# A change to a kernel

A Trainium2 kernel in raw Bass. Each change is traced through the code before it is run; then its result is given, and at the end why.

## The inputs

From the reference program:

~~~python
D_MODEL = 1024
BATCH = 1
SEQ = 256
DEPTH = 1
EPS = 1e-5
NEG_INF = -1e30
A_HEADS = 8
A_HEAD_DIM = 64
A_WIDTH = A_HEADS * A_HEAD_DIM
A_PATTERNS = ((128, 1), (512, 4), (2048, 16))
A_QBLOCK = 64
B_HEADS = 8
B_NOPE = 64
B_ROPE = 32
B_V = 64
B_WIDTH = B_HEADS * B_V
Q_LORA = 256
KV_LORA = 128
ROPE_THETA = 10000.0
B_QBLOCK = 128
OFF_QA = 0
OFF_KA = OFF_QA + A_WIDTH
OFF_VA = OFF_KA + A_WIDTH
OFF_CQ = OFF_VA + A_WIDTH
OFF_CKV = OFF_CQ + Q_LORA
OFF_KR = OFF_CKV + KV_LORA
OFF_GA = OFF_KR + B_ROPE
OFF_GB = OFF_GA + D_MODEL
IN_COLS = OFF_GB + D_MODEL
N_EXPERTS = 32
TOP_K = 4
D_EXPERT = D_MODEL
SWIGLU_LIMIT = 7.0
SWIGLU_ALPHA = 1.702
MOE_BLOCK = 256
kernel_name = "hybrid_dilated_mla_moe_encoder"
_drawn_inputs = setup_inputs
def setup_inputs(seed: int = 0) -> dict:
    key = jax.random.key(seed)
    ks = jax.random.split(key, 20)
    n = jax.random.normal
    f = jnp.float32
    return {
        "x": n(ks[0], (BATCH, SEQ, D_MODEL), f),
        "norm1_g": 1.0 + 0.02 * n(ks[1], (DEPTH, D_MODEL), f),
        "w_in": n(ks[2], (DEPTH, D_MODEL, IN_COLS), f) * D_MODEL ** -0.5,
        "q_a_norm_g": 1.0 + 0.02 * n(ks[3], (DEPTH, Q_LORA), f),
        "kv_a_norm_g": 1.0 + 0.02 * n(ks[4], (DEPTH, KV_LORA), f),
        "w_uq": n(ks[5], (DEPTH, Q_LORA, B_HEADS, B_NOPE + B_ROPE), f) * Q_LORA ** -0.5,
        "w_uk": n(ks[6], (DEPTH, KV_LORA, B_HEADS, B_NOPE), f) * KV_LORA ** -0.5,
        "w_uv": n(ks[7], (DEPTH, KV_LORA, B_HEADS, B_V), f) * KV_LORA ** -0.5,
        "w_a_out": n(ks[8], (DEPTH, A_WIDTH, D_MODEL), f) * A_WIDTH ** -0.5,
        "w_b_out": n(ks[9], (DEPTH, B_WIDTH, D_MODEL), f) * B_WIDTH ** -0.5,
        "w_o": n(ks[10], (DEPTH, D_MODEL, D_MODEL), f) * D_MODEL ** -0.5,
        "norm2_g": 1.0 + 0.02 * n(ks[11], (DEPTH, D_MODEL), f),
        "w_router": n(ks[12], (DEPTH, D_MODEL, N_EXPERTS), f) * D_MODEL ** -0.5,
        "b_router": 0.01 * n(ks[13], (DEPTH, N_EXPERTS), f),
        "w_gate_up": n(ks[14], (DEPTH, N_EXPERTS, D_MODEL, 2 * D_EXPERT), f) * D_MODEL ** -0.5,
        "b_gate_up": 0.02 * n(ks[15], (DEPTH, N_EXPERTS, 2 * D_EXPERT), f),
        "w_down": n(ks[16], (DEPTH, N_EXPERTS, D_EXPERT, D_MODEL), f) * D_EXPERT ** -0.5,
        "b_down": 0.02 * n(ks[17], (DEPTH, N_EXPERTS, D_MODEL), f),
        "final_g": 1.0 + 0.02 * n(ks[18], (D_MODEL,), f),
    }
def setup_inputs(seed=0):
    import zlib
    import numpy as np
    out = dict(_drawn_inputs(seed))
    spreads = {}
    factors = {'q_a_norm_g': 8.0,
     'kv_a_norm_g': 5.21,
     'b_gate_up': 5.153,
     'b_down': 24.136,
     'final_g': 24.584,
     'norm2_g': 3.252,
     'b_router': 4.075}
    for name, (base, spread) in spreads.items():
        noise = np.random.default_rng([zlib.crc32(name.encode()), seed]).standard_normal(out[name].shape)
        drawn = base * np.exp(spread * noise) if base else spread * noise
        out[name] = __import__('jax').numpy.asarray(drawn.astype(out[name].dtype))
    for name, factor in factors.items():
        out[name] = (out[name] * factor).astype(out[name].dtype)
    return out
~~~

## The kernel

This version passes the check below. Parts that the changes do not touch are left out, as marked.

~~~python
import math
from contextlib import ExitStack
import numpy as np
import concourse.bass as bass
from concourse import mybir
F32 = mybir.dt.float32
I32 = mybir.dt.int32
ALU = mybir.AluOpType
ACT = mybir.ActivationFunctionType
AX_X = mybir.AxisListType.X
P = 128
D = 1024
SEQ = 256
TT = SEQ // P
KT = D // P
EPS = 1e-5
HEADS = 8
HD = 64
AW = HEADS * HD
NOPE, ROPE = 64, 32
# ... lines 21 to 26 left out
SCALE_B = QK_B ** -0.5
# ... lines 28 to 30 left out
E = 32
# ... lines 32 to 34 left out
CAP = 64
ROUNDS = SEQ // CAP
BANK = 512
SLOT = 2048
RING = 24
LATE = 16
COLS = 20
FRONT = [("latent", 2), ("qk", 4), ("v", 2), ("uq", 1), ("uk", 1), ("uv", 1), ("gates", 8), ("out", 4), ("wo", 4)]
# ... lines 43 to 45 left out
N_FRONT = sum(n for _, n in FRONT)
UP_SLOTS = KT
DOWN_SLOTS = KT // 2
PER_EXPERT = UP_SLOTS + DOWN_SLOTS
PAIR = RING // PER_EXPERT
SPAN = 4
TURNS = E // PAIR
# ... lines 53 to 63 left out
    before = (p[:, None] < p[None, :]).astype(np.float32)
# ... lines 65 to 72 left out
    at, place = 0, {}
# ... lines 74 to 76 left out
    return np.concatenate([a.astype(np.float32) for a in parts.values()], 1), place
def rows_of(w, per):
    k, n = w.shape[0] // P, w.shape[1]
    return w.reshape(k // per, per, P, n).transpose(0, 2, 1, 3).reshape(k // per, P, per * n)
def pack_front(w_in, w_uq, w_uk, w_uv, w_a_out, w_b_out, w_o):
    slots = list(rows_of(w_in[:, OFF_LATENT:OFF_GATES], 4)) + list(rows_of(w_in[:, 0:2 * AW], 2))
    slots += list(rows_of(w_in[:, 2 * AW:3 * AW], 4))
    slots += list(rows_of(w_uq.reshape(Q_RANK, -1), 2)) + [w_uk.reshape(KV_RANK, -1), w_uv.reshape(KV_RANK, -1)]
    for g in range(8):
        slots += list(rows_of(w_in[:, OFF_GATES + g * 2 * P:OFF_GATES + (g + 1) * 2 * P], KT))
    for half in range(2):
        for w in (w_a_out, w_b_out):
            slots += list(rows_of(w[:, half * BANK:(half + 1) * BANK], 4))
    slots += list(rows_of(w_o, 2))
    packed = np.zeros((len(slots), P, SLOT), np.float32)
    for n, a in enumerate(slots):
        packed[n, :, :a.shape[1]] = a
    return packed
def pack_columns(x, *norms):
    packed = np.zeros((P, COLS + KT * SEQ), np.float32)
    at = 0
    for g in norms:
        packed[:, at:at + len(g) // P] = g.reshape(-1, P).T
        at += len(g) // P
    packed[:, COLS:] = x.T.reshape(KT, P, SEQ).transpose(1, 0, 2).reshape(P, -1)
    return packed
def pack_experts(w_gate_up, w_down):
# ... lines 104 to 111 stand in the diff
    with ExitStack() as ctx:
        def sb(name, shape, dt=F32):
            return ctx.enter_context(nc.sbuf_tensor(name, shape, dt))
        def sem(name):
            return ctx.enter_context(nc.semaphore(name))
        ring = sb("ring", [P, RING, SLOT])
# ... lines 118 to 120 left out
        sums = sb("sums", [P, 16])
# ... lines 122 to 133 left out
        flat = ring.rearrange("p s n -> p (s n)")
        def view(area, at, *shape):
            at += late[area][0] * SLOT
# ... lines 137 to 166 left out
        x2 = held(0, TT, D)
# ... lines 168 to 171 left out
        sig, y_e = (held(4096 + n * BANK, BANK) for n in range(2))
        actT, act_v = gate_c, up_c
# ... lines 174 to 176 left out
        gatedT = held(5888, 2, TT, P)
# ... lines 178 to 186 left out
        gf = flat[:, PER_EXPERT * SLOT:PER_EXPERT * SLOT + D]
        final = shaped(flat[:, (PER_EXPERT + 1) * SLOT:(PER_EXPERT + 2) * SLOT], TT, D)
# ... lines 189 to 194 left out
        slots, before, ones, fold = (cst(n) for n in ("slots", "before", "ones", "fold"))
        ps = ctx.enter_context(nc.psum_tensor("ps", [P, 8, BANK], F32))
        GATE, UP, Y, MIX, SUM = 0, 1, 2, 3, 4
# ... lines 198 to 201 left out
        s_bias, s_gf = sem("bias_loaded"), sem("final_g_loaded")
        opened = sem("sums_opened")
        loaded = [sem(f"slot_loaded{s}") for s in range(RING)]
        grouped = [sem(f"group_loaded{g}") for g in range(RING // SPAN)]
        freed = sem("ring_freed")
        squares, power, ms = sem("squares"), sem("power"), sem("mean_squares")
# ... lines 208 to 232 left out
        gT_done, gT_ready, up_done, clamped, sig_ready = (sem(n) for n in ("gatedT_done", "gatedT_ready", "up_done", "clamped", "sig_ready"))
        act_ready, actT_done, actT_ready, y_ready = (sem(n) for n in ("act_ready", "actT_done", "actT_ready", "y_ready"))
        first_banks = sem("first_banks_done")
        clamped2, raised, scattered = sem("clamped_up"), sem("raised"), sem("scattered")
        v_loaded, v_pick, v_gathered, v_xT, v_gTd, v_gT = (sem("over_" + n) for n in (
# ... lines 238 to 245 stand in the diff
        out_rows = out[0].rearrange("(t p) d -> p t d", p=P)
        up_rows = up_units.rearrange("s p n -> p s n")
        down_rows = down_units.rearrange("s p n -> p s n")
        front_rows = front_slots.rearrange("s p n -> p s n")
        def slot(n, *shape):
            return shaped(ring[:, n % LATE, 0:int(np.prod(shape))], *shape)
        def front_loads(at):
            return len(range(at, N_FRONT, LATE)) if at < LATE else 0
# ... lines 254 to 259 left out
        def fine(turn, at):
            return turn in (0, 1, TURNS - 1) or turn == TURNS - 2 and at % 2 == 0
        block = ctx.enter_context(nc.Block())
        @block.sync
        def _(sp):
            widths = {"latent": 4 * LATENT, "uq": 2 * HEADS * QK_B, "uk": HEADS * NOPE, "uv": HEADS * HD}
            front = []
            for name, count in FRONT:
                w = widths.get(name, SLOT)
                for n in range(FIRST[name], FIRST[name] + count):
                    front.append((ring[:, n % LATE, 0:w], front_rows[:, n, 0:w]))
# ... lines 271 to 273 left out
            def latent_half(n, half, signal):
                a, z = half * 2 * LATENT, (half + 1) * 2 * LATENT
                sp.dma_start(front[n][0][:, a:z], front[n][1][:, a:z]).then_inc(signal, 16)
# ... lines 277 to 285 left out
            sp.dma_start(const[:, :], table[:, 0:fixed_width]).then_inc(s_ident, 16)
            for n, (dst, src) in enumerate(front):
# ... lines 288 to 291 left out
                sp.dma_start(dst, src).then_inc(loaded[n % LATE], 16)
                if n == FIRST["qk"]:
                    sp.dma_start(tables, table[:, fixed_width:front_width]).then_inc(s_const, 16)
                if n == FIRST["qk"] + 3:
                    sp.dma_start(bias_tables, table[:, front_width:table_width]).then_inc(s_tab, 16)
# ... lines 297 to 299 left out
            def unit(i, g):
                u, j = divmod(g, PER_EXPERT // SPAN)
                if j < UP_SLOTS // SPAN:
                    return up_rows[:, bass.ds(i * (PAIR * UP_SLOTS // SPAN) + (u * UP_SLOTS // SPAN + j), 1), :]
                return down_rows[:, bass.ds(i * (PAIR * DOWN_SLOTS // SPAN) + (u * DOWN_SLOTS // SPAN + j - UP_SLOTS // SPAN), 1), :]
            def expert_load(i, at):
                g, part = divmod(at, SPAN)
                sp.dma_start(ring[:, at:at + 1, :], unit(i, g)[:, :, part * SLOT:(part + 1) * SLOT]).then_inc(loaded[at], 16)
            def after_front(ats):
                for at in ats:
                    sp.wait_ge(freed, max(range(at, N_FRONT, LATE)) + 1)
                    expert_load(0, at)
            def half_load(i, half, to, signal):
                sp.dma_start(to, unit(i, 0)[:, :, half * F:(half + 1) * F]).then_inc(signal, 16)
# ... lines 314 to 317 left out
            sp.wait_ge(freed, max(range(0, N_FRONT, LATE)) + 1)
# ... lines 319 to 335 left out
            def group_load(i, g):
                sp.wait_ge(freed, i * RING + (N_FRONT - RING + SPAN * (g + 1)))
                sp.dma_start(ring[:, SPAN * g:SPAN * (g + 1), :], unit(i, g)).then_inc(grouped[g], 16)
            def fine_load(i, at):
                sp.wait_ge(freed, i * RING + (N_FRONT - RING + at + 1))
                expert_load(i, at)
            sp.wait_ge(freed, N_FRONT + 1)
            half_load(1, 1, ring[:, 0:1, F:2 * F], loaded[0])
            order = (*range(UP_SLOTS), *range(PER_EXPERT, PER_EXPERT + UP_SLOTS), *range(UP_SLOTS, PER_EXPERT), *range(PER_EXPERT + UP_SLOTS, RING))
            for n in range(1, RING):
                sp.wait_ge(freed, N_FRONT + n + 1)
                expert_load(1, order[n])
            with sp.Fori(2, TURNS - 2) as i:
                for g in range(RING // SPAN):
                    group_load(i, g)
            for at in range(0, RING, 2):
# ... lines 352 to 363 stand in the diff
            sp.wait_ge(over_ready, 1)
            any_over = sp.value_load(over[0:1, ROUNDS * E:ROUNDS * E + 1])
            with sp.If(any_over > 0):
                done = sp.alloc_register("over_done_sp")
                sp.reg_mov(done, 0)
                with sp.Fori(1, ROUNDS) as r:
                    with sp.Fori(0, E) as e:
                        need = sp.value_load(over[0:1, bass.ds(r * E + e, 1)])
                        with sp.If(need > 0):
                            k = sp.snap(done)
                            row, low = sp.snap(e * (UP_SLOTS // SPAN)), sp.snap(e * (DOWN_SLOTS // SPAN))
                            sp.reg_add(done, done, 1)
                            sp.wait_ge(scattered, k + 1)
                            for j in range(UP_SLOTS // SPAN):
                                sp.dma_start(ring[:, SPAN * j:SPAN * (j + 1), :], up_rows[:, bass.ds(row + j, 1), :]).then_inc(v_loaded, 16)
                            for j in range(DOWN_SLOTS // SPAN):
                                at = UP_SLOTS + SPAN * j
# ... lines 381 to 390 stand in the diff
            pool.memset(eps[:, :], -0.5).then_inc(zeroed, 1)
            pool.memset(all_ones, 1.0).then_inc(ones_set, 1)
            pool.wait_ge(zeroed, 1)
            for t in range(TT):
                pool.wait_ge(ms, t + 1)
                pool.tensor_tensor(sums[:, 2 + t:3 + t], sums[:, 2 + t:3 + t], eps[:, 0:1], ALU.pow).then_inc(power, 1)
            pool.wait_ge(ms, 3)
            pool.tensor_tensor(sums[:, 8:12], sums[:, 8:12], eps[:, 0:4], ALU.pow).then_inc(power, 1)
            steps = 0
            def turn(rows, a, b, heads):
                nonlocal steps
                half = ROPE // 2
# ... lines 403 to 406 left out
                pool.tensor_tensor(a, rows, c, ALU.mult).then_inc(pool_step, 1)
                pool.tensor_tensor(b, rows, s, ALU.mult).then_inc(pool_step, 1)
                steps += 2
                pool.wait_ge(pool_step, steps)
                if heads:
                    pool.tensor_tensor(rows[:, :, :, 0:half], a[:, :, :, 0:half], b[:, :, :, half:ROPE], ALU.add)
                    return pool.tensor_tensor(rows[:, :, :, half:ROPE], a[:, :, :, half:ROPE], b[:, :, :, 0:half], ALU.add)
                pool.tensor_tensor(rows[:, :, 0:half], a[:, :, 0:half], b[:, :, half:ROPE], ALU.add)
                return pool.tensor_tensor(rows[:, :, half:ROPE], a[:, :, half:ROPE], b[:, :, 0:half], ALU.add)
# ... lines 416 to 422 left out
            for k in range(HEADS):
                if k >= 2:
                    pool.wait_ge(max_ready, k - 1)
                pool.tensor_scalar(bias_a[:, k % 2, :], dist, -2.0 ** (-8.0 * (k + 1) / HEADS), None, ALU.mult).then_inc(pool_step, 1)
# ... lines 427 to 432 left out
            pool.memset(y_e, 0.0).then_inc(cleared, 1)
# ... lines 434 to 436 left out
            for n in range(2 * TT):
                t = n % TT
                pool.wait_ge(ms, 4 + n)
                pool.tensor_tensor(sums[:, 2 + t:3 + t], sums[:, 2 + t:3 + t], eps[:, 0:1], ALU.pow).then_inc(power, 1)
# ... lines 441 to 444 left out
        def _(act):
            act.wait_ge(zeroed, 1)
            act.activation(warm[:, 0:1], eps[:, 0:1], ACT.Square)
            for t in range(TT):
                act.wait_ge(s_x[t], 16)
                act.activation(squared[:, t, 0:BANK], xrow[:, t, 0:BANK], ACT.Square, scale=D ** -0.5,
                               accum_out=sums[:, 12 + 2 * t:13 + 2 * t]).then_inc(squares, 1)
            for t in range(TT):
                act.wait_ge(freed, through("latent"))
                act.activation(cn[:, t, 0:Q_RANK], ps[:, 4 + t, 0:Q_RANK], ACT.Square, accum_out=sums[:, 4 + t:5 + t])
                act.activation(cn[:, t, Q_RANK:], ps[:, 4 + t, Q_RANK:Q_RANK + KV_RANK], ACT.Square,
                               accum_out=sums[:, 6 + t:7 + t]).then_inc(lat_sq, 1)
# ... lines 457 to 460 left out
            def exps(k):
                act.wait_ge(max_ready, k + 1)
                for t in range(TT):
                    src, scale = (probs[:, k % 2, t, :], 1.0) if k < HEADS else (ps[:, k % 2, t * SEQ:(t + 1) * SEQ], SCALE_B)
                    last = act.activation(probs[:, k % 2, t, :], src, ACT.Exp, bias=soft[:, k % 2, t:t + 1], scale=scale,
                                          accum_out=soft[:, k % 2, 2 + t:3 + t])
                last.then_inc(exp_done, 1)
            def take_probsT(k):
                act.wait_ge(pT_ps, k + 1)
                act.activation(probsT[:, k % 2], ps[:, 2 + k % 2, :].rearrange("p (a b) -> p a b", a=TT), ACT.Copy).then_inc(pT_ready, 1)
# ... lines 471 to 476 left out
            for p in range(HEADS // 2):
# ... lines 478 to 482 left out
                if p < 2:
                    act.wait_ge(*((uq_half, 1), (freed, through("uq")))[p])
                    act.activation(qb[:, p, 0:5 * QK_B], ps[:, 6, 0:5 * QK_B], ACT.Copy)
                    act.activation(qb[:, p, 5 * QK_B:], ps[:, 7, 0:3 * QK_B], ACT.Copy).then_inc(qb_ready, 1)
# ... lines 487 to 494 left out
            for p in range(HEADS // 2):
                act.wait_ge(bT_ps, 2 * p + 1)
                act.activation(qTb[0:QK_B, 2 * p:2 * p + 2, :], ps[0:QK_B, 4 + (2 * p + 2) % 4, :].rearrange("p (a b) -> p a b", a=2),
                               ACT.Copy).then_inc(bq_ready, 1)
# ... lines 499 to 504 left out
            for q in range(4):
                act.dma_start(up_bias[q * E:(q + 1) * E, :], b_gate_up[0][:, q * BANK:(q + 1) * BANK]).then_inc(s_bias, 16)
            act.wait_ge(freed, through("gates"))
            act.dma_start(x2, x_rows).then_inc(s_xagain, 16)
            act.wait_ge(cleared, 1)
            for n in range(2):
                act.dma_start(y_e[n * CAP:n * CAP + E, :], b_down[0][:, n * BANK:(n + 1) * BANK]).then_inc(down_bias_in, 16)
# ... lines 512 to 514 left out
            def x2_square(t, n):
                act.wait_ge(x2_ready, (1, 2, 3, 5)[2 * t + n])
                act.activation(ps[:, SUM + 2 * t + n, :], x2[:, t, n * BANK:(n + 1) * BANK], ACT.Square, scale=D ** -0.5,
                               accum_out=sums[:, 4 + 2 * t + n:5 + 2 * t + n]).then_inc(x2_sq, 1)
# ... lines 519 to 524 left out
            act.activation(x2T[:, 4:8, :], ps[:, 1, :].rearrange("p (a b) -> p a b", a=4), ACT.Copy).then_inc(x2T_a, 1)
# ... lines 526 to 533 left out
            for t in range(TT):
                act.wait_ge(top_ready, t + 1)
                last = act.activation(expo[:, t, :], logits[:, t, 0:E], ACT.Exp, bias=sums[:, 12 + t:13 + t])
            last.then_inc(expo_ready, 1)
            act.activation(warm[:, 1:2], eps[:, 0:1], ACT.Sigmoid)
            def take_gatedT(b, bank=MIX):
                return act.activation(gatedT[:, b].rearrange("p a b -> p (a b)"), ps[:, bank, 0:TT * P], ACT.Copy)
            act.wait_ge(first_ps, 1)
            take_gatedT(1, Y).then_inc(y_ready, 1)
            def first_pair():
                for u in range(PAIR):
                    act.wait_ge(gT_done, u + 1)
                    take_gatedT(u).then_inc(gT_ready, 1)
                    act.wait_ge(clamped, u + 1)
                    act.activation(sig, gate_c, ACT.Sigmoid, scale=ALPHA).then_inc(sig_ready, 1)
                act.wait_ge(freed, N_FRONT + PAIR * UP_SLOTS + DOWN_SLOTS)
# ... lines 550 to 555 stand in the diff
                    take_gatedT(u).then_inc(gT_ready, 1)
                    act.wait_ge(clamped, E - PAIR + u + 1)
# ... lines 558 to 565 stand in the diff
                    if isinstance(i, int) and (e < PAIR or e >= E - PAIR):
                        continue
                    act.wait_ge(gT_done, e + 1)
                    take_gatedT(u % 2).then_inc(gT_ready, 1)
                    act.wait_ge(clamped, e + 1)
                    act.activation(sig, gate_c, ACT.Sigmoid, scale=ALPHA).then_inc(sig_ready, 1)
                    act.wait_ge(freed, i * (UNROLL * PER_EXPERT) + (N_FRONT + (u + 1) * PER_EXPERT))
                    act.activation(y_e, ps[:, Y, :], ACT.Copy).then_inc(y_ready, 1)
# ... lines 574 to 581 left out
            with act.If(any_over > 0):
                done = act.alloc_register("over_done_act")
                act.reg_mov(done, 0)
                with act.Fori(1, ROUNDS) as r:
                    with act.Fori(0, E) as e:
                        need = act.value_load(over[0:1, bass.ds(r * E + e, 1)])
                        with act.If(need > 0):
                            k = act.snap(done)
                            act.wait_ge(v_gTd, k + 1)
                            take_gatedT(0).then_inc(v_gT, 1)
                            act.wait_ge(v_cl, k + 1)
                            act.activation(sig, gate_c, ACT.Sigmoid, scale=ALPHA).then_inc(v_sig, 1)
                            act.wait_ge(v_yd, k + 1)
                            act.activation(y_e, ps[:, Y, :], ACT.Copy).then_inc(v_y, 1)
# ... lines 596 to 616 stand in the diff
            step = [0]
            def step_wait():
                dve.wait_ge(dve_step, step[0])
            def stepped(ins):
                ins.then_inc(dve_step, 1)
                step[0] += 1
            for k in range(KT):
                if k in (0, 2, 4):
                    dve.wait_ge(s_xT[k // 2], 16)
                dve.tensor_scalar(hT[:, k, :], hT[:, k, :], g1[:, k:k + 1], None, ALU.mult).then_inc(hT_ready, 1)
            dve.wait_ge(s_ident, 16)
            for t in range(TT):
                dve.wait_ge(s_x[t], 16)
                stepped(dve.tensor_tensor_reduce(squared[:, t, BANK:D], xrow[:, t, BANK:D], xrow[:, t, BANK:D], 1.0 / D, 0.0,
                                                 ALU.mult, ALU.add, sums[:, 13 + 2 * t:14 + 2 * t]))
                step_wait()
                dve.wait_ge(squares, t + 1)
                dve.scalar_tensor_tensor(out=sums[:, 2 + t:3 + t], in0=sums[:, 12 + 2 * t:13 + 2 * t], scalar=EPS,
                                         in1=sums[:, 13 + 2 * t:14 + 2 * t], op0=ALU.add, op1=ALU.add).then_inc(ms, 1)
            for t in range(TT):
                dve.wait_ge(power, t + 1)
                dve.tensor_scalar(diag[:, t, :], ident, sums[:, 2 + t:3 + t], None, ALU.mult).then_inc(diag_ready, 1)
            dve.wait_ge(row_ready, 1)
            for j in range(4):
                dve.wait_ge(*((hT_read, 1), (freed, 1), (hT_read, 2), (freed, 2))[j])
                dve.tensor_tensor(hT[:, 2 * j:2 * j + 2, :], hT[:, 2 * j:2 * j + 2, :], ps[:, 6, 0:SEQ].unsqueeze(1).to_broadcast([P, 2, SEQ]),
                                  ALU.mult).then_inc(hT_normed, 1)
# ... lines 644 to 649 left out
            dve.tensor_scalar(sums[:, 8:12], sums[:, 8:12], EPS, None, ALU.add).then_inc(ms, 1)
# ... lines 651 to 653 left out
            dve.wait_ge(power, 3)
# ... lines 655 to 668 left out
            dve.tensor_scalar(cT[:, 2, :], ps[:, 5, 0:SEQ], gkv, None, ALU.mult).then_inc(cT_ready, 1)
            def maxes(k):
# ... lines 671 to 683 left out
                dve.tensor_scalar(soft[:, b, 0:2], soft[:, b, 6:8], -1.0 if k < HEADS else -SCALE_B, None, ALU.mult).then_inc(max_ready, 1)
# ... lines 685 to 715 left out
            dve.tensor_tensor(router_w, router_w, g2_col.unsqueeze(2).to_broadcast([P, KT, E]), ALU.mult).then_inc(router_ready, 1)
# ... lines 717 to 736 left out
            def residual(t, n, part=slice(0, BANK)):
                dve.wait_ge(*((wo_done, 1), (wo_done, 1), (wo_done, 2), (freed, through("wo")))[2 * t + n])
                a, z = n * BANK + part.start, n * BANK + part.stop
                dve.tensor_tensor(x2[:, t, a:z], x2[:, t, a:z], ps[:, SUM + 2 * t + n, part], ALU.add).then_inc(x2_ready, 1)
# ... lines 741 to 743 left out
            def take_last_x2T(part):
                dve.wait_ge(x2T_ps, 4 + part)
                dve.tensor_copy(x2T[:, 4 + 2 * part:6 + 2 * part, :],
                                ps[:, (MIX, UP)[part], 0:2 * P].rearrange("p (a b) -> p a b", a=2)).then_inc(x2T_v, 1)
            def mean_square(t):
                return dve.scalar_tensor_tensor(out=sums[:, 2 + t:3 + t], in0=sums[:, 4 + 2 * t:5 + 2 * t], scalar=EPS,
                                                in1=sums[:, 5 + 2 * t:6 + 2 * t], op0=ALU.add, op1=ALU.add)
            def choose(t):
                dve.wait_ge(power, 4 + t)
# ... lines 753 to 763 left out
                dve.tensor_scalar(sums[:, 12 + t:13 + t], best[:, t, 0:1], -1.0, None, ALU.mult).then_inc(top_ready, 1)
# ... lines 765 to 776 left out
            def take_xT(to, rows, k):
                n = to.shape[2]
                scale = g2_col[:, k:k + n].unsqueeze(2).unsqueeze(3).to_broadcast([P, n, PAIR, CAP])
# ... lines 780 to 784 left out
            mean_square(0).then_inc(ms, 1)
# ... lines 786 to 794 left out
            mean_square(1).then_inc(ms, 1)
# ... lines 796 to 798 left out
            take_xT(homes(0, 0)[:, :, 0:2], ps[:, GATE, 0:SEQ], 0).then_inc(xT_low, 1)
            dve.wait_ge(gathered_mid, 1)
            take_xT(homes(0, 0)[:, :, 2:4], ps[:, MIX, 0:SEQ], 2).then_inc(xT_mid, 1)
# ... lines 802 to 825 left out
            dve.tensor_scalar(over[0:1, ROUNDS * E:ROUNDS * E + 1], sums[0:1, 14:15], float(CAP), None, ALU.is_gt).then_inc(over_ready, 1)
# ... lines 827 to 845 left out
            def raise_and_activate(e):
                dve.wait_ge(clamped, e + 1)
                dve.wait_ge(clamped2, e + 1)
                dve.scalar_tensor_tensor(out=up_c, in0=up_c, scalar=1.0, in1=gate_c, op0=ALU.add, op1=ALU.mult).then_inc(raised, 1)
                dve.wait_ge(raised, e + 1)
                dve.wait_ge(sig_ready, e + 1)
                dve.tensor_tensor(act_v, up_c, sig, ALU.mult).then_inc(act_ready, 1)
            def pair_chain(e, base):
                dve.wait_ge(up_done, e + 1)
                clamp_up().then_inc(clamped2, 1)
                dve.wait_ge(freed, base + UP_SLOTS)
# ... lines 857 to 859 left out
            def spare_actT(pair):
                dve.tensor_copy(spare[pair % 2], ps[:, MIX, :].rearrange("p (a n) -> p a n", a=2)).then_inc(actT_ready, 1)
            def first_pair():
# ... lines 863 to 869 left out
                dve.tensor_copy(actT, ps[:, MIX, :]).then_inc(actT_ready, 1)
# ... lines 871 to 873 left out
                take_xT(homes(1, 1), ps[:, MIX, :], 4).then_inc(xT_ready, 1)
                build_gated(1, PAIR + 1, PAIR + 1).then_inc(gated_ready, 1)
            def last_pair():
# ... lines 877 to 879 left out
                pair_chain(E - 1, base + UP_SLOTS)
                dve.tensor_copy(actT, ps[:, MIX, :]).then_inc(actT_ready, 1)
            def experts(i):
                for u in range(UNROLL):
# ... lines 884 to 892 left out
                    dve.wait_ge(freed, i * (UNROLL * PER_EXPERT) + (N_FRONT + u * PER_EXPERT + UP_SLOTS))
# ... lines 894 to 896 left out
                    dve.tensor_copy(actT, ps[:, MIX, :]).then_inc(actT_ready, 1)
                    dve.wait_ge(gathered, e + 2)
                    take_xT(homes(u // PAIR + 1, u % PAIR), ps[:, UP, :], 4 * (u % PAIR)).then_inc(xT_ready, 1)
                    build_gated(u % 2, e + 2, e + 2).then_inc(gated_ready, 1)
            first_pair()
            experts(0)
            with dve.Fori(1, E // UNROLL - 1) as i:
# ... lines 904 to 909 stand in the diff
                dve.wait_ge(scattered, 1)
                done = dve.alloc_register("over_done_dve")
                dve.reg_mov(done, 0)
                with dve.Fori(1, ROUNDS) as r:
                    with dve.Fori(0, E) as e:
                        need = dve.value_load(over[0:1, bass.ds(r * E + e, 1)])
                        with dve.If(need > 0):
                            k = dve.snap(done)
# ... lines 918 to 920 left out
                            dve.tensor_tensor(xT_over, ps[:, MIX, :].rearrange("p (k s) -> p k s", k=KT),
                                              g2_col.unsqueeze(2).to_broadcast([P, KT, CAP]), ALU.mult).then_inc(v_xT, 1)
                            dve.wait_ge(v_up, k + 1)
                            clamp_up().then_inc(v_cl2, 1)
                            dve.wait_ge(v_gate, k + 1)
                            clamp_gate().then_inc(v_cl, 1)
                            dve.wait_ge(v_cl, k + 1)
                            dve.wait_ge(v_cl2, k + 1)
                            dve.scalar_tensor_tensor(out=up_c, in0=up_c, scalar=1.0, in1=gate_c, op0=ALU.add, op1=ALU.mult).then_inc(v_raised, 1)
                            dve.wait_ge(v_raised, k + 1)
                            dve.wait_ge(v_sig, k + 1)
                            dve.tensor_tensor(act_v, up_c, sig, ALU.mult).then_inc(v_act, 1)
                            dve.wait_ge(v_aTd, k + 1)
                            dve.tensor_copy(actT, ps[:, MIX, :]).then_inc(v_aT, 1)
# ... lines 935 to 958 stand in the diff
                pe.wait_ge(loaded[n % LATE], 16 * (n // LATE + 1))
            pe.wait_ge(ones_set, 1)
            for n in range(9):
                pe.matmul(ps[:, 7, 0:P], all_ones, all_ones, start=True, stop=True)
            for k in range(KT):
# ... lines 964 to 999 left out
            def scores_a(p):
                for t in range(TT):
                    for o in range(2):
                        rows = slice(o * HD, (o + 1) * HD)
# ... lines 1004 to 1134 left out
            def turn_last_rows(part):
                pe.wait_ge(x2_ready, 4 + part)
# ... lines 1137 to 1158 left out
            def picked(bank, q, k, t, first, last):
                return pe.matmul(ps[:, bank, q * 2 * CAP:(q + 1) * 2 * CAP], x2[:, t, k * P:(k + 1) * P], pick[:, t, :], start=first, stop=last,
                                 skip_group_check=True)
            def gather_first(t, ks):
                for k in ks:
                    bank, q = ((GATE, k), (MIX, k - 2), (Y, k - 4))[min(k // 2, 2)]
# ... lines 1165 to 1227 left out
            def lhs(rows, k):
                a = k % 4 * P + k // 4 * CAP
                return rows[:, a:a + CAP]
            def halves(at):
                return ring[:, at, 0:F], ring[:, at, F:2 * F]
# ... lines 1233 to 1240 left out
            def up_biases(b):
                for bank, n in ((GATE, 0), (UP, 1), (GATE, 1), (UP, 0)):
                    rows = slice(E * (2 * (bank - GATE) + n), E * (2 * (bank - GATE) + n + 1))
                    pe.matmul(ps[n * CAP:(n + 1) * CAP, bank, :], expert_row[rows, b, :], up_bias[rows, :], start=False, stop=False,
                              skip_group_check=True)
            def spare_lhs(pair):
                return lambda k: spare[pair % 2][:, k % 4 // 2, k % 2 * P + k // 4 * CAP:k % 2 * P + (k // 4 + 1) * CAP]
            def down_tile(k, w, first, last, act_of=lambda k: lhs(actT, k), bank=Y):
                for n in range(2):
                    done = pe.matmul(ps[n * CAP:(n + 1) * CAP, bank, :], act_of(k), w[:, n * BANK:(n + 1) * BANK],
                                     start=first, stop=last, skip_group_check=True)
                return done
            def scatter(b, n):
                t, half = divmod(n, 2)
                rows = slice(half * CAP, (half + 1) * CAP)
                return pe.matmul(ps[:, SUM + n, :], gatedT[rows, b, t, :], y_e[rows, :], start=False, stop=False, skip_group_check=True)
            pe.wait_ge(down_bias_in, 32)
            pe.wait_ge(xT_low, 1)
            def fine_count(turn, at):
                return 16 * (front_loads(at) + sum(fine(n, at) for n in range(turn + 1)))
            def first_pair():
                def first_weights(at):
                    pe.wait_ge(loaded[at], fine_count(0, at))
# ... lines 1264 to 1267 left out
                def first_down(u, act_of):
                    for j in range(DOWN_SLOTS):
                        w = first_weights(u * PER_EXPERT + UP_SLOTS + j)
                        down_tile(2 * j, w[0], j == 0, False, act_of)
                        down_tile(2 * j + 1, w[1], False, j == DOWN_SLOTS - 1, act_of).then_inc(freed, 1)
# ... lines 1273 to 1288 left out
                pe.wait_ge(y_ready, 1)
# ... lines 1290 to 1293 left out
                for k in range(KT):
# ... lines 1295 to 1298 left out
                    up_tile(homes(0, k // 4)[:, 1, k % 4, :], k, first_weights(PER_EXPERT + k), up_done).then_inc(freed, 1)
# ... lines 1300 to 1309 left out
                pe.wait_ge(y_ready, 2)
# ... lines 1311 to 1323 left out
            def last_pair():
                def last_weights(at):
                    pe.wait_ge(loaded[at], fine_count(TURNS - 1, at))
                    return halves(at)
                pair = E // PAIR - 1
                for u in range(PAIR):
                    e = E - PAIR + u
                    for k in range(KT):
# ... lines 1332 to 1335 left out
                        up_tile(homes(pair, k // 4)[:, u, k % 4, :], k, last_weights(u * PER_EXPERT + k), up_done).then_inc(freed, 1)
# ... lines 1337 to 1343 left out
                    if u == 0:
                        pe.wait_ge(y_ready, e + 1)
                        for n in range(2 * TT):
                            scatter(1, n)
                        pe.wait_ge(clamped2, e + 1)
                        pe.wait_ge(clamped, e + 1)
                for j in range(DOWN_SLOTS):
                    w = last_weights(UP_SLOTS + j)
                    down_tile(2 * j, w[0], j == 0, False, spare_lhs(1))
                    down_tile(2 * j + 1, w[1], False, j == DOWN_SLOTS - 1, spare_lhs(1)).then_inc(freed, 1)
                pe.wait_ge(gT_ready, E)
# ... lines 1355 to 1375 stand in the diff
                    e = i * UNROLL + u
                    if static and (e < PAIR or e >= E - PAIR):
                        continue
                    b = u % 2
                    pair = u // PAIR
                    def use(j):
                        at = u % PAIR * PER_EXPERT + j
                        turn = i * (UNROLL // PAIR) + pair
                        if static and fine(turn, at):
                            pe.wait_ge(loaded[at], fine_count(turn, at))
                        elif at % SPAN == 0 and not (static and turn == TURNS - 2):
                            pe.wait_ge(grouped[at // SPAN], i * (16 * UNROLL // PAIR) + 16 * (pair - 1))
                        return halves(at)
# ... lines 1389 to 1395 left out
                    pe.wait_ge(y_ready, e + 1)
                    for n in range(2 * TT):
                        scatter(1 - b, n)
# ... lines 1399 to 1409 left out
                    for j in range(DOWN_SLOTS):
                        w = use(UP_SLOTS + j)
                        down_tile(2 * j, w[0], j == 0, False)
                        down_tile(2 * j + 1, w[1], False, j == DOWN_SLOTS - 1).then_inc(freed, 1)
                    pe.wait_ge(xT_ready, e + 2)
            first_pair()
            experts(0)
            with pe.Fori(1, E // UNROLL - 1) as i:
# ... lines 1418 to 1426 stand in the diff
                done = pe.alloc_register("over_done_pe")
                pe.reg_mov(done, 0)
                with pe.Fori(1, ROUNDS) as r:
                    with pe.Fori(0, E) as e:
                        need = pe.value_load(over[0:1, bass.ds(r * E + e, 1)])
                        with pe.If(need > 0):
                            k = pe.snap(done)
# ... lines 1434 to 1437 left out
                            pe.wait_ge(v_loaded, k * (16 * PER_EXPERT // SPAN) + 16 * PER_EXPERT // SPAN)
                            for j in range(KT):
                                last = up_tile(xT_over[:, j, :], j, halves(j), v_up)
                                if j == 0:
                                    up_biases(0)
                            last.then_inc(v_gate, 1)
# ... lines 1444 to 1447 left out
                            for j in range(KT):
                                last = down_tile(j, slot(UP_SLOTS + j // 2, 2, D)[:, j % 2, :], j == 0, j == KT - 1)
                            last.then_inc(v_yd, 1)
                            pe.wait_ge(v_y, k + 1)
                            for n in range(2 * TT):
                                last = scatter(0, n)
                            last.then_inc(scattered, 1)
                            pe.reg_add(done, done, 1)
# ... lines 1456 to 1460 left out
def kernel(**inputs):
    import concourse.bacc as bacc
    from concourse.bass_utils import run_bass_kernel_spmd
    nc = bacc.Bacc("TRN2", target_bir_lowering=False, num_devices=1, dynamic_dma_scratch_size=1024)
    given = {"x": np.ascontiguousarray(inputs["x"])}
    given["x_cols"] = pack_columns(*(np.asarray(inputs[name])[0] for name in ("x", "norm1_g", "q_a_norm_g", "kv_a_norm_g", "norm2_g")))
# ... lines 1467 to 1472 stand in the diff
        arrays[f"in_{name}"] = a
        args.append(nc.dram_tensor(f"in_{name}", a.shape, mybir.dt.from_np(a.dtype), kind="ExternalInput").ap())
    out = nc.dram_tensor("out", (1, SEQ, D), F32, kind="ExternalOutput").ap()
    build(nc, *args, out)
    return run_bass_kernel_spmd(nc, [arrays], core_ids=[0]).results[0]["out"]
~~~

## The check

Each version is built for the chip and then run in the instruction-level simulator with its race detector on. The run must end, and the outputs must be finite and agree with the reference within bounds. A version can fail by a data race, a semaphore race, a deadlock, NaN or inf, wrong values, a read of memory that it has not written, or a refusal by the build. The simulator fills memory that was never written with NaN and refuses most reads of bytes that still belong to an earlier tile. The race detector takes semaphore waits and drains, with what follows from them, as order. Queue order serves between TensorE's matmuls and transposes, except in the row-tile case below; on another engine it does not order a compute instruction's write after an earlier compute instruction's read, whatever the distance. It also counts as data races, when nothing orders them, two engines on one PSUM bank and 32-partition quadrant, reads included; two matmuls from different row tiles of one tiling mode into one bank and quadrant; and two Pool instructions in which different Q7 cores both read or both write the same 16 partitions, the cores being counted from each operand's start partition. A wait on an engine's compute instruction covers its earlier compute instructions. Most reads of SBUF or PSUM bytes last written under another tensor's name are refused, padding included.

## Change 1, to the kernel above

~~~diff
--- before.py
+++ after.py
@@ -104,8 +104,10 @@
     ups = w_gate_up.reshape(E, KT // SPAN, SPAN, P, 2 * F).transpose(0, 1, 3, 2, 4).reshape(-1, P, SPAN * SLOT)
     downs = w_down.reshape(E, KT, P, D).transpose(0, 2, 1, 3).reshape(-1, P, SPAN * SLOT)
     return np.ascontiguousarray(ups), np.ascontiguousarray(downs)
+def pack_last_down(w):
+    return np.ascontiguousarray(w.reshape(KT, P, 2, BANK).transpose(1, 2, 0, 3).reshape(P, -1))
 def build(nc, x, x_cols, w_router, b_router, b_gate_up, b_down, final_g,
-          front_slots, up_units, down_units, table, out):
+          front_slots, up_units, down_units, last_down, table, out):
     place = constants()[1]
     table_width = sum(n for _, n in place.values())
     fixed_width, front_width = place["cos"][0], place["dist"][0]
@@ -238,8 +240,8 @@
             "loaded", "pick", "gathered", "xT", "gatedT_done", "gatedT"))
         v_up, v_cl, v_sig, v_act, v_aTd, v_aT, v_yd, v_y = (sem("over_" + n) for n in (
             "up_done", "clamped", "sig", "act", "actT_done", "actT", "y_done", "y"))
-        v_gate, v_cl2, v_raised = sem("over_gate_done"), sem("over_clamped_up"), sem("over_raised")
-        last_half = sem("last_half_loaded")
+        v_gate, v_cl2, v_raised, v_again = sem("over_gate_done"), sem("over_clamped_up"), sem("over_raised"), sem("over_squares")
+        last_half, last_quarter, quarters = sem("last_half_loaded"), sem("last_quarter_loaded"), sem("quarters_scattered")
         weighed = sem("weighed")
         fin_sq, fin_ready, fin_odd, s_out = sem("fin_squares"), sem("fin_ready"), sem("fin_odd_ready"), sem("stored")
         x_rows = x[0].rearrange("(t p) d -> p t d", p=P)
@@ -352,12 +354,20 @@
                 g, part = divmod(at, SPAN)
                 sp.wait_ge(freed, (TURNS - 2) * RING + (N_FRONT - RING + at + 2))
                 sp.dma_start(ring[:, at:at + 2, :], unit(TURNS - 2, g)[:, :, part * SLOT:(part + 2) * SLOT]).then_inc(loaded[at], 16)
-            for at in order[:RING - 1]:
+            for at in order[:RING - DOWN_SLOTS]:
                 fine_load(TURNS - 1, at)
-            sp.wait_ge(freed, N_FRONT + (TURNS - 1) * RING)
-            for half, signal in enumerate((last_half, loaded[RING - 1])):
-                part = slice(half * D, (half + 1) * D)
-                sp.dma_start(ring[:, RING - 1:RING, part], unit(TURNS - 1, RING // SPAN - 1)[:, :, (SPAN - 1) * SLOT + half * D:(SPAN - 1) * SLOT + (half + 1) * D]).then_inc(signal, 16)
+            def last_down_load(a, z, signal):
+                at, rows = RING - DOWN_SLOTS + a // SLOT, last_down.rearrange("p (a n) -> p a n", a=1)
+                sp.dma_start(ring[:, at:at + 1, a % SLOT:a % SLOT + z - a], rows[:, :, a:z]).then_inc(signal, 16)
+            for j in range(DOWN_SLOTS):
+                at = RING - DOWN_SLOTS + j
+                sp.wait_ge(freed, (TURNS - 1) * RING + (N_FRONT - RING + at + 1))
+                if j < DOWN_SLOTS - 1:
+                    last_down_load(j * SLOT, (j + 1) * SLOT, loaded[at])
+            a, z = (DOWN_SLOTS - 1) * SLOT, DOWN_SLOTS * SLOT
+            last_down_load(a, a + SLOT // 2, last_half)
+            last_down_load(a + SLOT // 2, z - SLOT // 4, last_quarter)
+            last_down_load(z - SLOT // 4, z, loaded[RING - 1])
             sp.wait_ge(freed, N_FRONT + (TURNS - 1) * RING + PER_EXPERT + 1)
             sp.dma_start(gf, final_g.rearrange("(a d) -> a d", a=1).to_broadcast([P, D])).then_inc(s_gf, 16)
             sp.wait_ge(freed, N_FRONT + E * PER_EXPERT)
@@ -381,10 +391,9 @@
                                 sp.dma_start(ring[:, at:at + SPAN, :], down_rows[:, bass.ds(low + j, 1), :]).then_inc(v_loaded, 16)
                         sp.nop()
                 sp.nop()
-            for n, m in enumerate((0, 3)):
-                t, cols = m // 2, slice(m % 2 * BANK, (m % 2 + 1) * BANK)
-                sp.wait_ge(fin_ready, n + 1)
-                sp.dma_start(out_rows[:, t:t + 1, cols], final[:, t:t + 1, cols]).then_inc(s_out, 16)
+            for t in range(TT):
+                sp.wait_ge(fin_ready, t + 1)
+                sp.dma_start(out_rows[:, t:t + 1, BANK:D], final[:, t:t + 1, BANK:D]).then_inc(s_out, 16)
             sp.wait_ge(s_out, 16 * 2 * TT)
         @block.gpsimd
         def _(pool):
@@ -550,6 +559,10 @@
                 act.activation(y_e, ps[:, Y, :], ACT.Copy).then_inc(y_ready, 1)
                 act.wait_ge(freed, N_FRONT + PAIR * PER_EXPERT)
                 act.activation(y_e, ps[:, Y, :], ACT.Copy).then_inc(y_ready, 1)
+            def final_square(t, n):
+                act.wait_ge(*((first_banks, 2 * n + t + 1) if n + t < 2 else (scattered, 1)))
+                return act.activation((x2 if n else final)[:, t, BANK:D], ps[:, SUM + 2 * t + n, :], ACT.Square, scale=D ** -0.5,
+                                      accum_out=sums[:, 4 + 2 * t + n:5 + 2 * t + n]).then_inc(fin_sq, 1)
             def last_pair():
                 for u in range(PAIR):
                     act.wait_ge(gT_done, E - PAIR + u + 1)
@@ -558,8 +571,13 @@
                     act.activation(sig, gate_c, ACT.Sigmoid, scale=ALPHA).then_inc(sig_ready, 1)
                 act.wait_ge(freed, N_FRONT + E * PER_EXPERT - DOWN_SLOTS)
                 act.activation(y_e, ps[:, Y, :], ACT.Copy).then_inc(y_ready, 1)
+                act.wait_ge(freed, N_FRONT + E * PER_EXPERT - DOWN_SLOTS // 2)
+                act.activation(y_e[:, 0:SEQ], ps[:, MIX, 0:SEQ], ACT.Copy).then_inc(y_ready, 1)
+                final_square(0, 0)
+                act.wait_ge(weighed, 1)
+                final_square(1, 0)
                 act.wait_ge(freed, N_FRONT + E * PER_EXPERT)
-                act.activation(y_e, ps[:, MIX, :], ACT.Copy).then_inc(y_ready, 1)
+                act.activation(y_e[:, SEQ:BANK], ps[:, GATE, 0:SEQ], ACT.Copy).then_inc(y_ready, 1)
             def experts(i):
                 for u in range(UNROLL):
                     e = i * UNROLL + u
@@ -596,21 +614,20 @@
                             act.wait_ge(scattered, k + 2)
                             act.reg_add(done, done, 1)
                         act.nop()
+                for t in range(TT):
+                    act.activation(x2[:, t, 0:BANK], ps[:, SUM + 2 * t, :], ACT.Square, scale=D ** -0.5,
+                                   accum_out=sums[:, 4 + 2 * t:5 + 2 * t]).then_inc(v_again, 1)
                 act.nop()
             for t in range(TT):
-                for n in range(2):
-                    act.wait_ge(*((first_banks, 1), (first_banks, 2), (weighed, 1), (scattered, 1))[2 * t + n])
-                    act.activation(x2[:, t, n * BANK:(n + 1) * BANK], ps[:, SUM + 2 * t + n, :], ACT.Square, scale=D ** -0.5,
-                                   accum_out=sums[:, 4 + 2 * t + n:5 + 2 * t + n]).then_inc(fin_sq, 1)
-            def last_scale(m, ready):
-                t, cols = m // 2, slice(m % 2 * BANK, (m % 2 + 1) * BANK)
+                final_square(t, 1)
+            def last_scale(t):
                 act.wait_ge(power, 6 + t)
-                act.wait_ge(weighed, ready)
-                act.activation(final[:, t, cols], final[:, t, cols], ACT.Copy, scale=sums[:, 2 + t:3 + t]).then_inc(fin_odd, 1)
-                act.wait_ge(fin_odd, m)
-                act.dma_start(out_rows[:, t:t + 1, cols], final[:, t:t + 1, cols]).then_inc(s_out, 16)
-            last_scale(1, 3)
-            last_scale(2, 1)
+                act.activation(final[:, t, 0:BANK], final[:, t, 0:BANK], ACT.Copy, scale=sums[:, 2 + t:3 + t]).then_inc(fin_odd, 1)
+                act.wait_ge(fin_odd, t + 1)
+                act.dma_start(out_rows[:, t:t + 1, 0:BANK], final[:, t:t + 1, 0:BANK]).then_inc(s_out, 16)
+            act.wait_ge(weighed, 2)
+            for t in range(TT):
+                last_scale(t)
             act.wait_ge(s_out, 16 * 2 * TT)
         @block.vector
         def _(dve):
@@ -904,6 +921,13 @@
                 experts(i)
             experts(E // UNROLL - 1)
             last_pair()
+            def weigh(t):
+                return dve.tensor_tensor(final[:, t, 0:BANK], ps[:, SUM + 2 * t, :], gf[:, 0:BANK], ALU.mult)
+            dve.wait_ge(s_gf, 16)
+            dve.wait_ge(first_banks, 2)
+            weigh(1).then_inc(weighed, 1)
+            dve.wait_ge(fin_sq, 1)
+            weigh(0).then_inc(weighed, 1)
             dve.wait_ge(over_ready, 1)
             any_over = dve.value_load(over[0:1, ROUNDS * E:ROUNDS * E + 1])
             with dve.If(any_over > 0):
@@ -935,24 +959,17 @@
                             dve.wait_ge(scattered, k + 2)
                             dve.reg_add(done, done, 1)
                         dve.nop()
+                dve.wait_ge(v_again, TT)
+                for t in range(TT):
+                    weigh(t)
                 dve.nop()
-            def weigh(t, n):
-                dve.wait_ge(*((fin_sq, 1), (fin_sq, 2), (first_banks, 3))[2 * t + n])
-                dve.tensor_tensor(final[:, t, n * BANK:(n + 1) * BANK], ps[:, SUM + 2 * t + n, :], gf[:, n * BANK:(n + 1) * BANK], ALU.mult).then_inc(weighed, 1)
-            dve.wait_ge(s_gf, 16)
-            weigh(1, 0)
-            weigh(0, 0)
-            dve.wait_ge(fin_sq, 2)
-            mean_square(0).then_inc(ms, 1)
-            weigh(0, 1)
-            dve.wait_ge(fin_sq, 4)
-            mean_square(1).then_inc(ms, 1)
-            dve.wait_ge(weighed, 2)
-            dve.wait_ge(power, 6)
-            dve.tensor_scalar(final[:, 0, 0:BANK], final[:, 0, 0:BANK], sums[:, 2:3], None, ALU.mult).then_inc(fin_ready, 1)
-            dve.wait_ge(power, 7)
-            dve.scalar_tensor_tensor(out=final[:, 1, BANK:D], in0=ps[:, SUM + 3, :], scalar=sums[:, 3:4], in1=gf[:, BANK:D],
-                                     op0=ALU.mult, op1=ALU.mult).then_inc(fin_ready, 1)
+            for t in range(TT):
+                dve.wait_ge(fin_sq, 3 + t)
+                mean_square(t).then_inc(ms, 1)
+            for t in range(TT):
+                dve.wait_ge(power, 6 + t)
+                dve.scalar_tensor_tensor(out=final[:, t, BANK:D], in0=ps[:, SUM + 2 * t + 1, :], scalar=sums[:, 2 + t:3 + t], in1=gf[:, BANK:D],
+                                         op0=ALU.mult, op1=ALU.mult).then_inc(fin_ready, 1)
         @block.tensor
         def _(pe):
             def arrived(n):
@@ -1355,21 +1372,44 @@
                 pe.wait_ge(act_ready, E)
                 turn(act_v).then_inc(actT_done, 1)
                 pe.wait_ge(actT_ready, E)
-                for j in range(DOWN_SLOTS):
-                    at = PER_EXPERT + UP_SLOTS + j
-                    if j == DOWN_SLOTS - 1:
-                        pe.wait_ge(last_half, 16)
-                        w = halves(at)
-                    else:
-                        w = last_weights(at)
-                    down_tile(2 * j, w[0], j == 0, False, bank=MIX)
-                    if j == DOWN_SLOTS - 1:
-                        w = last_weights(at)
-                    down_tile(2 * j + 1, w[1], False, j == DOWN_SLOTS - 1, bank=MIX).then_inc(freed, 1)
-                    if j == 1:
-                        pe.wait_ge(y_ready, E)
-                        for n in range(2 * TT):
-                            scatter(0, n)
+                def part_of_down(half, k, w):
+                    for n in range(2):
+                        done = pe.matmul(ps[n * CAP:(n + 1) * CAP, (MIX, GATE)[half], 0:SEQ], lhs(actT, k), w[:, n * SEQ:(n + 1) * SEQ],
+                                         start=k == 0, stop=k == KT - 1, skip_group_check=True)
+                    return done
+                def scatter_half(half):
+                    for m, (t, n) in enumerate(((0, 0), (1, 1), (0, 1), (1, 0))):
+                        rows = slice(n * CAP, (n + 1) * CAP)
+                        if m == 2:
+                            pe.wait_ge(quarters, 2 * half + 2)
+                        done = pe.matmul(ps[:, SUM + 2 * t + half, n * SEQ:(n + 1) * SEQ], gatedT[rows, 1, t, :], y_e[rows, half * SEQ:(half + 1) * SEQ],
+                                         start=False, stop=False, skip_group_check=True)
+                        if m < 2:
+                            done.then_inc(quarters, 1)
+                        else:
+                            done.then_inc(scattered if half and m == 3 else first_banks, 1)
+                for half in range(2):
+                    for k in range(KT):
+                        at = PER_EXPERT + UP_SLOTS + 2 * half + k // 4
+                        if at == RING - 1:
+                            if k in (4, 6):
+                                pe.wait_ge((last_half, last_quarter)[k // 2 - 2], 16)
+                            if k == 7:
+                                pe.wait_ge(loaded[at], fine_count(TURNS - 1, at))
+                        elif k % 4 == 0:
+                            last_weights(at)
+                        last = part_of_down(half, k, ring[:, at, k % 4 * BANK:(k % 4 + 1) * BANK])
+                        if k % 4 == 3:
+                            last.then_inc(freed, 1)
+                            if half == 0 and k == 3:
+                                pe.wait_ge(y_ready, E)
+                                for n in range(2 * TT):
+                                    scatter(0, n)
+                            if half == 1 and k == 3:
+                                pe.wait_ge(y_ready, E + 1)
+                                scatter_half(0)
+                pe.wait_ge(y_ready, E + 2)
+                scatter_half(1)
             def experts(i):
                 static = isinstance(i, int)
                 for u in range(UNROLL):
@@ -1418,9 +1458,6 @@
                 experts(i)
             experts(E // UNROLL - 1)
             last_pair()
-            pe.wait_ge(y_ready, E + 1)
-            for n in range(2 * TT):
-                scatter((E - 1) % 2, n).then_inc(first_banks if n < 3 else scattered, 1)
             pe.wait_ge(over_ready, 1)
             any_over = pe.value_load(over[0:1, ROUNDS * E:ROUNDS * E + 1])
             with pe.If(any_over > 0):
@@ -1467,6 +1504,7 @@
     given.update({name: np.ascontiguousarray(inputs[name]) for name in INPUTS[1:]})
     given["front"] = pack_front(*(np.asarray(inputs[name])[0] for name in FRONT_WEIGHTS))
     given["up"], given["down"] = pack_experts(np.asarray(inputs["w_gate_up"])[0], np.asarray(inputs["w_down"])[0])
+    given["last_down"] = pack_last_down(np.asarray(inputs["w_down"])[0, E - 1])
     given["table"] = constants()[0]
     arrays, args = {}, []
     for name, a in given.items():
~~~

### Trace

1. Hunks in order.
- Host: `pack_last_down`; new argument `last_down`, shape [128, 8192].
- New semaphores `v_again`, `last_quarter`, `quarters`.
- SP: last turn loads `order[:20]` as before; slots 20 to 23 come from `last_down`, slot 23 in three pieces.
- SP stores: `final[:, t, BANK:D]` after `fin_ready` t+1.
- ACT: `final_square` (banks 4 to 7, `sums` 4 to 7); the `y_e` copy is split (MIX, GATE), with two squares between.
- ACT overflow tail: squares of banks 4 and 6 again, `v_again`; `last_scale(t)` on `final[:, t, 0:BANK]`.
- DVE: `weigh(t)` before the `If` and again inside; new tail.
- PE: `part_of_down`, `scatter_half`; the old four scatters leave.
- Host: `given["last_down"]` between `down` and `table`, matching the signature.

2. Layout. `reshape(KT, P, 2, BANK).transpose(1, 2, 0, 3)` gives column half·4096 + k·512 + c. Slot index 2·half + k//4, offset k%4·512, which is PE's `at = 20 + 2*half + k//4` and `k % 4 * BANK`. In `part_of_down`, partitions n·64 get output columns half·512 + n·256. ACT copies these to `y_e[:, half*256:]`. `scatter_half` puts rows n into bank SUM+2t+half, columns n·256. Output column half·512 + n·256 + c lands at its place. `gatedT` index 1 equals (E−1)%2.

3. SP counts. N_FRONT = 27, TURNS = 16. `order[:20]` drops slots 20 to 23. Waits: 360+3+at+1 = 384, 385, 386, 387; the old constant for slot 23 was 27+360 = 387, and `fine_load` uses the same formula. `loaded[at]` still gets one increment of 16 per slot, so `fine_count` holds. Slot 23 pieces: 0:1024 (k = 4, 5, `last_half`), 1024:1536 (k = 6, `last_quarter`), 1536:2048 (k = 7, `loaded[23]`). PE's `k // 2 - 2` gives 0 and 1. Each piece has its own semaphore, so no partial count can meet a wait.

4. `freed` in the last pair: 387+16 = 403, u=0 down to 407, then four increments at `k % 4 == 3`: 408, 409 (half 0 done), 410, 411. ACT waits 407, 409, 411. Bank MIX is complete at 409, GATE at 411.

5. `y_ready`: old PE waited E+1 for the last copy, so the Y copy is count 32, MIX copy 33, GATE copy 34; PE waits E, E+1, E+2. Is `y_e` overwritten before `scatter(0, n)` reads it? Those four matmuls sit after 408 and before the matmul that raises 409. ACT's wait on 409 covers them. The GATE copy writes columns 256:512 after 411; `scatter_half(0)` reads 0:256 only.

6. Is GATE free for `part_of_down(1, 0)`? Its last reader is DVE's clamp for expert 31; `raise_and_activate` waits `clamped`, and PE waits `act_ready` E. MIX's reader `tensor_copy(actT, ...)` is covered by `actT_ready` E. `start=k == 0` clears bits only in the quadrants each n writes, so the two groups stay apart.

7. Row tiles. The Trainium skill, "PSUM — Partial Sum Buffer", states that different row tiles may not write one bank at once. For half 0: m0 rows 0:64 bank 4, m1 rows 64:128 bank 6, m2 rows 64:128 bank 4, m3 rows 0:64 bank 6. `pe.wait_ge(quarters, 2 * half + 2)` before m2 (2, then 4) separates m0/m2 and m1/m3. Against the earlier `scatter(0, n)`: bank 6 had rows 0:64, m1 has 64:128. The chain 409, MIX copy, `y_ready` 33 orders them; for banks 5 and 7, 411 and `y_ready` 34 do.

8. `first_banks`: half 0 gives 1 (bank 4), 2 (bank 6); half 1 m2 gives 3 (bank 5); m3 raises `scattered` (bank 7). `final_square` waits 2n+t+1: (0,0) 1, (1,0) 2, (0,1) 3, (1,1) `scattered`. All increments come from PE in order.

9. Two engines on one bank. Bank 4: ACT squares, DVE `weigh(0)` follows `fin_sq` 1. Bank 6: DVE `weigh(1)` first, ACT follows `act.wait_ge(weighed, 1)`. Banks 5 and 7: DVE reads after `fin_sq` 3 and 4. PE's half 1 matmuls meanwhile write GATE, 5 and 7 only.

10. `final` and `gf`. `gf` is slot 12 columns 0:1024, `final` is slots 13:14, 2048 wide, that is slot 13. Early squares write `final[:, t, BANK:D]` after 409; slot 13's last PE read was at 397, its load seen by PE. DVE's later write there follows `fin_sq` 3+t, which covers squares 1 and 2. Late squares write `x2`; the old code wrote it under the same waits at the same place, and PE's gather reads precede the increments waited on. `gf` load waits 400, unchanged.

11. Deadlock? The `s_gf` DMA needs 400 only. DVE `weigh(1)` needs `first_banks` 2, which needs `y_ready` 33, which needs 409. ACT then waits `weighed` 1, then 411, then copies GATE; PE raises 411 with nothing from ACT after the MIX copy. No cycle. `ms` 6, 7 feed `power` 6, 7 (Pool waits `ms` 4+n, n = 2, 3). `s_out`: two SP and two ACT stores give 64. `last_scale` reads `final[:, t, 0:BANK]` after `weighed` 2; `fin_odd` counts 1, 2.

12. Overflow branch: is it taken? Mean load is 256·4/32 = 32 tokens, deviation about 5.3 when balanced; CAP is 64. `norm2_g` scales logits to deviation about 3.25, `b_router` is 0.04. A common component across tokens could skew loads, since sharp attention is not assured in branch A, but doubling one expert is unlikely. Not provable on paper.

13. If taken. Overflow scatters into banks 4 and 6 against the early reads: ACT's squares 1, 2 are covered by its later increments (`y_ready` 34, `v_y`); DVE's `weigh` reads by `v_xT`, `v_aT`. SP's overflow loads fill slots 0:12, below `gf` and `final`. ACT's repeated squares follow `act.wait_ge(scattered, k + 2)`, and DVE follows `v_again`. The repeated `weigh(t)` carry no increment. ACT's `last_scale` waits `power` 6+t, from `ms`, raised by `mean_square(t)`, a later DVE instruction, so they are covered. The rewrite of `final[:, t, 0:BANK]` on DVE: `weigh(0)`'s first write is followed by later DVE increments that DVE itself waits on (`v_cl`, `v_raised`). `sums` 4 and 6 rewritten on ACT: earlier writes are covered through `v_sig`, `v_act`, PE's `scattered`. `mean_square` reads them after `v_again`. The lines at 574 to 581 are left out.

14. Legality. DVE operations take one PSUM input; matmul outputs are 256 fp32 within a bank, at partitions 0 or 64. ACT's scale pointer is SBUF. Three more semaphores and no new SBUF. The `rearrange` with `a=1` yields [128, 1, 8192], matching the 3-D ring slices. `sums` 4 to 7 had earlier readers (`mean_square` before routing among them) long covered.

15. Weighing. No certain fault appears in counts, layout or order. The riskiest new access is two row tiles writing one SUM bank in `scatter_half`, closed by `pe.wait_ge(quarters, 2 * half + 2)`; next is bank 6 shared by DVE and ACT, closed by `act.wait_ge(weighed, 1)`. A residual risk is a race in the overflow branch if the data reaches it. The version should pass.

Verdict before the run: it passes the check (chance of passing: 80 in 100).

### Result

The version passed the check. It also gave the right result on a Trainium2 chip.

## Why change 1 passed

A near version failed with a data race:

~~~text
PsumBankConflict: PSUM bank conflict (core 0): PE WRITE(ps) and the earlier PE WRITE(ps) both use PSUM bank 4, partitions 0-31, and nothing orders them: the earlier instruction is PE instruction #2797 and engine PE is only synchronized with PE instructions through #2788. PSUM collision: two Tensor Engine matmuls from different row tiles (stationary operands at SBUF partitions 0 and 64, tiling mode 64x128) write the same PSUM bank quadrant (partitions 0-127 and 0-127) without ordering. The PE array runs different row tiles of one tiling mode concurrently; on trn2 this is NRT error 1004 (PSUM_COLLISION) at 4 or more fp32 columns per matmul and silently wrong sums at 1-2 columns.
[cut]
~~~

From that version to this one:

~~~diff
--- before.py
+++ after.py
@@ -242,5 +242,5 @@
             "up_done", "clamped", "sig", "act", "actT_done", "actT", "y_done", "y"))
         v_gate, v_cl2, v_raised, v_again = sem("over_gate_done"), sem("over_clamped_up"), sem("over_raised"), sem("over_squares")
-        last_half, last_quarter = sem("last_half_loaded"), sem("last_quarter_loaded")
+        last_half, last_quarter, quarters = sem("last_half_loaded"), sem("last_quarter_loaded"), sem("quarters_scattered")
         weighed = sem("weighed")
         fin_sq, fin_ready, fin_odd, s_out = sem("fin_squares"), sem("fin_ready"), sem("fin_odd_ready"), sem("stored")
@@ -562,5 +562,5 @@
             def final_square(t, n):
                 act.wait_ge(*((first_banks, 2 * n + t + 1) if n + t < 2 else (scattered, 1)))
-                return act.activation(x2[:, t, n * BANK:(n + 1) * BANK], ps[:, SUM + 2 * t + n, :], ACT.Square, scale=D ** -0.5,
+                return act.activation((x2 if n else final)[:, t, BANK:D], ps[:, SUM + 2 * t + n, :], ACT.Square, scale=D ** -0.5,
                                       accum_out=sums[:, 4 + 2 * t + n:5 + 2 * t + n]).then_inc(fin_sq, 1)
             def last_pair():
@@ -1381,7 +1381,11 @@
                     for m, (t, n) in enumerate(((0, 0), (1, 1), (0, 1), (1, 0))):
                         rows = slice(n * CAP, (n + 1) * CAP)
+                        if m == 2:
+                            pe.wait_ge(quarters, 2 * half + 2)
                         done = pe.matmul(ps[:, SUM + 2 * t + half, n * SEQ:(n + 1) * SEQ], gatedT[rows, 1, t, :], y_e[rows, half * SEQ:(half + 1) * SEQ],
                                          start=False, stop=False, skip_group_check=True)
-                        if m >= 2:
+                        if m < 2:
+                            done.then_inc(quarters, 1)
+                        else:
                             done.then_inc(scattered if half and m == 3 else first_banks, 1)
                 for half in range(2):
~~~

The weakest place is `scatter_half`. Each SUM bank now takes two matmuls from different row tiles: for half 0, m0 (rows 0:64) and m2 (rows 64:128) write bank SUM+0 = 4, m1 (rows 64:128) and m3 (rows 0:64) write bank 6. Their columns are disjoint, but both write partitions 0 to 127. The Trainium skill, "PSUM — Partial Sum Buffer", states that different row tiles may not access one bank at once and that software must order them; the message says the same, so queue order on PE does not serve here.

The line that keeps it right is `pe.wait_ge(quarters, 2 * half + 2)` before m2. m0 and m1 each raise `quarters` by 1, so the wait is met at 2 for half 0 and 4 for half 1, only after both have completed.

The near version had neither the wait nor the increments. Its message names bank 4, stationary operands at partitions 0 and 64, PE instruction #2797 against synchronization through #2788. In the code that fits m0 and m2 of `scatter_half(0)`: `y_ready` 33 orders PE through the matmul that raises 409, and the eight half 1 matmuls for k 0 to 3 stand between that one and m0, as #2789 to #2796 stand between the message's two numbers. The diff also moves the output of the early `final_square` calls from `x2` to `final`. The message does not name that change, and it cannot order two PE writes; it likely keeps `x2` whole for the gathers of the overflow branch, whose lines are left out. The whole-bank `scatter(b, n)` needs no such wait, since rows 0:64 go to banks 4 and 6 and rows 64:128 to banks 5 and 7. Whether the overflow branch ran is not shown.

The trace in hindsight. Step 7 decided it: the m0/m2 pair and the `quarters` wait of 2 match the near version's failure at bank 4. The m1/m3 pair and the wait of 4 are the same case at banks 6, 5 and 7, which the message does not show. One clause of step 10 is inexact: the late squares do not all keep the old waits, since the square of bank 5 waited for `first_banks` 2 and now waits for 3. Each value marks the last scatter into that bank, so the conclusion stands. The counts 384 to 387, 403, 407 to 411 and `y_ready` 32 to 34 recount correctly. Step 6 rested on left-out lines for the DVE clamp reading GATE. Step 10 took the slot-13 view from `shaped` and the earlier readers of `x2` partly from unprinted code. Step 12 was an estimate, and step 13 leaned on left-out overflow lines. The pass settles the ordinary path; it does not show whether the overflow branch was taken, so step 13 stays unconfirmed.

To carry over. When a change splits a matmul so that stationary operands at partitions 0 and 64, in one tiling mode, write the same PSUM bank and quadrant, even at disjoint columns, check for a wait that covers the earlier matmul (on its own increment or on what follows from it), or an explicit drain, before the later one, and recount that wait's value for each repeat.
